# A change to a kernel

A Trainium2 kernel in raw Bass. Each change is traced through the code before it is run; then its result is given, and at the end why.

## The inputs

From the reference program:

~~~python
D_MODEL = 1024
BATCH = 1
SEQ = 256
DEPTH = 2
D_MIX = D_MODEL
D_FF = 2816
NSA_HEADS = 8
NSA_KV_GROUPS = 2
NSA_HEAD_DIM = 64
NSA_GROUP_SIZE = NSA_HEADS // NSA_KV_GROUPS
NSA_OUT = NSA_HEADS * NSA_HEAD_DIM
NSA_KV_DIM = NSA_KV_GROUPS * NSA_HEAD_DIM
CMP_BLOCK = 32
CMP_STRIDE = 16
SLC_BLOCK = 64
SLC_TOPK = 8
WINDOW = 512
Q_BLOCK = 128
POOL_WINDOWS = (2, 4, 8, 16)
POOL_GROUPS = 4
POOL_GROUP_DIM = 64
POOL_DIM = POOL_GROUPS * POOL_GROUP_DIM
GLA_HEADS = 4
GLA_KEY_DIM = 32
GLA_VAL_DIM = 64
GLA_GATE_RANK = 16
GLA_TAU = 16.0
GLA_CHUNK = 64
GLA_QK = GLA_HEADS * GLA_KEY_DIM
GLA_OUT = GLA_HEADS * GLA_VAL_DIM
IN_SPLITS = (NSA_OUT, NSA_KV_DIM, NSA_KV_DIM, NSA_KV_DIM, NSA_KV_DIM, NSA_KV_DIM, NSA_KV_DIM,
             3 * NSA_HEADS, POOL_DIM, GLA_QK, GLA_QK, GLA_OUT, GLA_GATE_RANK, GLA_OUT)
D_IN = NSA_OUT + 6 * NSA_KV_DIM + 3 * NSA_HEADS + POOL_DIM + 2 * GLA_QK + 2 * GLA_OUT + GLA_GATE_RANK
ALPHA = (2.0 * DEPTH) ** 0.25
LN_EPS = 1e-5
def setup_inputs(seed=0):
    out = dict(first_inputs(seed))
    for name, value in second_inputs(seed + 1).items():
        if name != "x":
            out[name + "_2"] = value
    return out
def setup_inputs(seed=0):
    import zlib
    import numpy as np
    out = dict(_drawn_inputs(seed))
    spreads = {}
    factors = {'gla_ba': 4.08, 'gla_norm_g': 3.192}
    for name, (base, spread) in spreads.items():
        noise = np.random.default_rng([zlib.crc32(name.encode()), seed]).standard_normal(out[name].shape)
        drawn = base * np.exp(spread * noise) if base else spread * noise
        out[name] = __import__('jax').numpy.asarray(drawn.astype(out[name].dtype))
    for name, factor in factors.items():
        out[name] = (out[name] * factor).astype(out[name].dtype)
    return out
~~~

## The kernel

This version passes the check below. Parts that the changes do not touch are left out, as marked.

~~~python
from contextlib import ExitStack
import math
import concourse.bass as bass
from concourse import mybir
F32 = mybir.dt.float32
F32R = mybir.dt.float32r
ALU = mybir.AluOpType
ACT = mybir.ActivationFunctionType
AX = mybir.AxisListType
P = 128
D = 1024
KT = D // P
SEQ = 256
TT = SEQ // P
# ... lines 15 to 23 left out
CW = 256
RAW = 5
SPLIT = 4
FF_STEPS = D_FF // CW
MLP_STEPS = D_FF_2 // CW
# ... lines 29 to 32 left out
class Signal:
    def __init__(self, ctx, nc, name, per):
        self.sem, self.per = ctx.enter_context(nc.semaphore(name)), per
# ... lines 36 to 45 left out
    def wait(self, n=None):
# ... lines 47 to 50 left out
def column_pieces(w, pieces):
    out, at = [], 0
    for c0, n in pieces:
# ... lines 54 to 65 left out
def gates_second(wi, gates, n):
    chunks = [column_pieces(wi, [(c, CW)]) for c in range(0, gates, CW)]
# ... lines 68 to 82 left out
FFN_ORDER, MLP_ORDER = ffn_order(), mlp_order()
# ... lines 84 to 86 left out
def mlstm_columns(kind, j):
    return (MLSTM_GATES, 16) if kind == "g" else ({"q": 0, "k": 512, "v": 1024, "o": 2048}[kind] + CW * j, CW)
def weight_plan(w):
    plan, start = [], {}
    for l in range(DEPTH):
        for j in range(2):
            if j == 1:
                start["mix", l] = len(plan)
                wi = w["w_in"][l]
                plan.append(column_pieces(wi, [(NSA_VS, P), (NSA_VW, P)]))
                plan.append(column_pieces(wi, [(POOL_U, 256)]))
                for f0 in (0, 128):
                    plan.append(column_pieces(wi, [(NSA_Q + f0, 64), (NSA_Q + f0 + 256, 64),
                                                   (NSA_Q + f0 + 64, 64), (NSA_Q + f0 + 320, 64)]))
                for c0 in (NSA_KC, NSA_VC):
                    plan.append(column_pieces(wi, [(c0, 64), (c0, 64), (c0 + 64, 64), (c0 + 64, 64)]))
                plan.append(column_pieces(wi, [(NSA_KS, P), (NSA_KW, P)]))
                plan.append(column_pieces(wi, [(GLA_Q, 256)]))
                plan.append(column_pieces(wi, [(GLA_K, P), (NSA_GATE, 24), (GLA_A, 16)]))
                plan.append(column_pieces(wi, [(GLA_V, 256)]))
                plan.append(column_pieces(wi, [(GLA_R, 256)]))
                start["mix_out", l] = len(plan)
                wo = w["w_out"][l]
                plan += [mixed_row_pieces(wo, 0), mixed_row_pieces(wo, 256), row_pieces(wo, 512), row_pieces(wo, 768)]
            start["ffn", l, j] = len(plan)
            wg, wu, wd = w["ffn_wg"][l, j], w["ffn_wu"][l, j], w["ffn_wd"][l, j]
            for kind, s in FFN_ORDER:
                plan.append(row_pieces(wd, s * CW) if kind == "rows" else column_pieces(wg if kind == "gate" else wu, [(s * CW, CW)]))
    for i in range(DEPTH_2):
        start["in", i] = len(plan)
        if i % 3 == 0:
            wi, wo = w["gdn_w_in_2"][i // 3], w["gdn_w_out_2"][i // 3]
            plan += gates_second(wi, GDN_QKV + GDN_Z, GDN_AB)
        elif i % 3 == 1:
            wi, wo = w["mlstm_w_in_2"][0], w["mlstm_w_out_2"][0]
            plan += [column_pieces(wi, [mlstm_columns(kind, j)]) for kind, j in ML_ORDER]
        else:
            wi, wo = w["diff_w_in_2"][0], w["diff_w_out_2"][0]
            plan += [column_pieces(wi, [(1024 * "qkv".index(kind) + CW * j, CW)]) for kind, j in DF_ORDER]
        start["out", i] = len(plan)
        plan += [row_pieces(wo, r) for r in range(0, D, CW)]
        start["mlp", i] = len(plan)
        w1, w2 = w["mlp_w1_2"][i], w["mlp_w2_2"][i]
        for kind, s in MLP_ORDER:
            plan.append(row_pieces(w2, s * CW) if kind == "rows" else column_pieces(w1, [(s * CW, CW)]))
    return plan, start
# ... lines 133 to 137 left out
CONST_AT = {}
_at = 0
for _name, _n in (("ident", P), ("upto", P), ("after", P), ("causal", 3 * P), ("cmp_mask", 2 * N_CMP), ("has_cmp", 2)):
    CONST_AT[_name] = (_at, _at + _n)
    _at += _n
N_CONST = _at
def shape_constants():
# ... lines 145 to 151 left out
    put("ident", s == t)
# ... lines 153 to 175 left out
    hidden = np.where(t // CHUNK <= s // CHUNK, 0.0, NEG)
    return {
        "const_main": c,
        "const_pool": pool.astype(np.float32),
        "const_levels": levels.reshape(P, -1),
        "const_heads": heads.astype(np.float32),
        "const_rope": np.ascontiguousarray(rope.reshape(P, -1), np.float32),
        "const_tri": (s <= t).astype(np.float32),
        "const_chunks": np.concatenate([hidden, np.zeros((P, P)), hidden], 1).astype(np.float32),
    }
def two_block_model(nc, w, out):
    plan, start = weight_plan(w)
# ... lines 188 to 194 stand in the diff
    def sb(name, shape, dt=F32):
        return ctx.enter_context(nc.sbuf_tensor(name, shape, dt))
    def signal(name, per):
        return Signal(ctx, nc, name, per)
    def semaphore(name):
        return ctx.enter_context(nc.semaphore(name))
    weights_at = -(-nc.sbuf_base // 32) * 32
    raw = sb("raw", [P, RAW, KT * CW])
    w_lo = nc.alloc_sbuf_tensor_at("w_lo", [P, RAW, KT * CW], F32R, offset=weights_at)
    w_hi = sb("w_hi", [P, SPLIT, KT * CW], F32R)
    x = sb("x", [P, TT, D])
    aT_hi = sb("aT_hi", [P, KT, SEQ], F32R)
    aT_lo = sb("aT_lo", [P, KT, SEQ], F32R)
    h_hi = sb("h_hi", [P, 4, 512], F32R)
    h_lo = sb("h_lo", [P, 4, 512], F32R)
    gb = sb("gb", [P, 2, D])
    NW = 10
    ws = [sb(f"ws{k}", [P, 2048]) for k in range(NW)]
    consts = sb("consts", [P, N_CONST])
    ones = sb("ones", [P, 1])
    small = sb("small", [P, 640])
    ps = ctx.enter_context(nc.psum_tensor("ps", [P, 8, 512], F32))
    c_at = {name: slice(a, b) for name, (a, b) in CONST_AT.items()}
    ident = consts[:, c_at["ident"]]
# ... lines 219 to 224 stand in the diff
    out_stored = semaphore("out_stored")
    gain_landed = semaphore("gain_landed")
    gate_act = semaphore("gate_activated")
    hid_made = semaphore("hidden_made")
    hid_turned = semaphore("hidden_turned")
    hid_hi = semaphore("hidden_hi_ready")
    hid_lo = semaphore("hidden_lo_ready")
    ln_var = signal("ln_variance", TT)
    ln_rstd = signal("ln_rstd", TT)
    y_bank = signal("y_bank_summed", 3)
    ln_done = signal("ln_done", TT)
    turned = signal("turned_by_pe", 2 * TT)
    aT_hi_set = signal("aT_hi_set", 2 * TT)
    aT_lo_set = signal("aT_lo_set", 2 * TT)
    act_chain = semaphore("act_chain")
    dve_chain = semaphore("dve_chain")
    pool_chain = semaphore("pool_chain")
# ... lines 242 to 249 left out
    def hi_slot(n):
        return w_hi[:, n % SPLIT, :]
    def lo_slot(n):
        return w_lo[:, n % RAW, :]
    def by_cols(slot):
        return slot.rearrange("p (k c) -> p k c", c=CW)
    def by_rows(slot):
        return slot.rearrange("p (r c) -> p r c", c=D)
    def used_part(slot, n):
        pieces = plan[n]
        if pieces[0][0] != "cols":
            return slot
        width = sum(p[2] for p in pieces)
        if width == CW:
            return slot
        return by_cols(slot)[:, :, 0:width]
    def load_chunk(sp, n):
        if n >= RAW:
            sp.wait_ge(weights_used, n - RAW + 1)
        slot = raw[:, n % RAW, :]
        for piece in plan[n]:
            if piece[0] == "half":
                _, g, r, src = piece
                dst = slot[64 * g:64 * g + 64, r * D:(r + 1) * D]
            elif piece[0] == "cols":
                _, at, size, src = piece
                dst = by_cols(slot)[:, :, at:at + size]
# ... lines 277 to 282 stand in the diff
        act.wait_ge(raw_landed[n % RAW], landed[n])
        if n >= SPLIT:
            act.wait_ge(weights_used, n - SPLIT + 1)
        nc.scalar.copy(used_part(hi_slot(n), n), used_part(raw[:, n % RAW, :], n)).then_inc(hi_ready, 1)
    def split_low(dve, n):
        if n >= n_chunks:
            return
        dve.wait_ge(hi_ready, n + 1)
        nc.vector.tensor_tensor(used_part(lo_slot(n), n), used_part(raw[:, n % RAW, :], n),
                                used_part(hi_slot(n), n).bitcast(F32), ALU.subtract).then_inc(lo_ready, 1)
    def product(pe, dst, l_hi, l_lo, r_hi, r_lo, start, stop):
        nc.tensor.matmul(dst, l_hi, r_hi, start=start, stop=False)
        nc.tensor.matmul(dst, l_hi, r_lo, start=False, stop=False)
        return nc.tensor.matmul(dst, l_lo, r_hi, start=False, stop=stop)
    def features_product(pe, n, bank, tiles=2, xpass=None, between=None):
        pe.wait_ge(lo_ready, n + 1)
        hi, lo = by_cols(hi_slot(n)), by_cols(lo_slot(n))
        for ft in range(tiles):
            if ft and between is not None:
                between()
            for k in range(KT):
                if xpass is not None and ft == 0 and k % 4 == 0:
                    pe.wait_ge(aT_lo_set.sem, aT_lo_set.count(xpass, 2 + k // 4))
                last = product(pe, ps[:, bank, ft * SEQ:(ft + 1) * SEQ], hi[:, k, ft * P:(ft + 1) * P],
                               lo[:, k, ft * P:(ft + 1) * P], aT_hi[:, k, :], aT_lo[:, k, :], k == 0, k == KT - 1)
        last.then_inc(weights_used, 1)
    def tokens_part(pe, n, bank, t, half, width=CW):
        hi, lo = by_cols(hi_slot(n)), by_cols(lo_slot(n))
        for k in range(4 * half, 4 * half + 4):
            last = product(pe, ps[:, bank, t * CW:t * CW + width], aT_hi[:, k, t * P:(t + 1) * P],
                           aT_lo[:, k, t * P:(t + 1) * P], hi[:, k, 0:width], lo[:, k, 0:width], k == 0, k == KT - 1)
        return last
    def tokens_product(pe, n, bank, width=CW):
        pe.wait_ge(lo_ready, n + 1)
        for t in range(TT):
            for half in range(2):
                last = tokens_part(pe, n, bank, t, half, width)
        last.then_inc(weights_used, 1)
    def open_stage(pe, n, edge):
# ... lines 322 to 327 stand in the diff
        pe.wait_ge(lo_ready, n + 2)
# ... lines 329 to 336 stand in the diff
        tokens_part(pe, n, 0, 1, 1).then_inc(weights_used, 1)
        tokens_part(pe, n + 1, 1, 1, 0)
        tokens_part(pe, n + 1, 1, 1, 1).then_inc(weights_used, 1)
    def last_rows(pe, chunks, turn):
        for b in range(4):
            t, c = b // 2, slice(b % 2 * 512, b % 2 * 512 + 512)
            for q, (n, l_hi, l_lo, wait) in enumerate(chunks):
                if b == 0:
                    wait()
                    pe.wait_ge(lo_ready, n + 1)
                hi = by_rows(hi_slot(n))
                lo = by_rows(lo_slot(n))
# ... lines 349 to 361 left out
    def rows_product(pe, n, l_hi, l_lo, first=False):
        pe.wait_ge(lo_ready, n + 1)
        hi = by_rows(hi_slot(n))
        lo = by_rows(lo_slot(n))
# ... lines 366 to 377 left out
    def turn_hidden(pe, hid, s, bank):
        pe.wait_ge(hid_made, hid + 1)
        h = hidden_buffer(s).rearrange("p (t c) -> p t c", t=TT)
        for ft in range(2):
            for t in range(TT):
                last = nc.tensor.transpose(ps[:, bank, ft * SEQ + t * P:ft * SEQ + (t + 1) * P], h[:, t, ft * P:(ft + 1) * P], ident)
        last.then_inc(hid_turned, 1)
    def turned_hidden_scalar(act, hid, n_turned, s, bank):
        act.wait_ge(hid_turned, n_turned)
        nc.scalar.copy(h_hi[:, s % 3, :], ps[:, bank, :]).then_inc(hid_hi, 1)
    def turned_hidden_vector(dve, hid, s, bank):
        dve.wait_ge(hid_hi, hid + 1)
        nc.vector.tensor_tensor(h_lo[:, s % 3, :], ps[:, bank, :], h_hi[:, s % 3, :].bitcast(F32), ALU.subtract).then_inc(hid_lo, 1)
# ... lines 391 to 393 left out
    def hidden_split(dve, hid, s):
# ... lines 395 to 397 left out
        nc.vector.tensor_tensor(h_lo[:, s % 3, :], hidden_buffer(s), h_hi[:, s % 3, :].bitcast(F32), ALU.subtract).then_inc(hid_lo, 1)
# ... lines 399 to 406 left out
    def ffn_tensor(pe, l, j, edge):
        n0, hid0 = start["ffn", l, j], hid_before["ffn", l, j]
        open_stage(pe, n0, edge)
        for u, (kind, s) in list(enumerate(FFN_ORDER))[2:-2]:
# ... lines 411 to 417 left out
        hidden_last_rows(pe, FFN_ORDER, n0, hid0, 3 * l + 2 * j)
    def ffn_scalar(act, l, j):
        n0, hid0 = start["ffn", l, j], hid_before["ffn", l, j]
        gate = [ws[0][:, 0:512], ws[0][:, 512:1024]]
        for u, (kind, s) in enumerate(FFN_ORDER):
            if (kind, s) == ("gate", 1):
                turned_hidden_scalar(act, hid0, turned_before["ffn", l, j] + 1, 0, 4)
            if 1 <= u < len(FFN_ORDER) - 1:
                split_high(act, n0 + u + 3)
# ... lines 427 to 431 left out
    def ffn_vector(dve, l, j):
        n0, hid0 = start["ffn", l, j], hid_before["ffn", l, j]
        gate = [ws[0][:, 0:512], ws[0][:, 512:1024]]
        for u, (kind, s) in enumerate(FFN_ORDER):
# ... lines 436 to 442 left out
            if 1 <= u < len(FFN_ORDER) - 1:
                split_low(dve, n0 + u + 3)
    def mlp_tensor(pe, i, edge):
        n0, hid0 = start["mlp", i], hid_before["mlp", i]
# ... lines 447 to 449 left out
        open_stage(pe, n0, edge)
# ... lines 451 to 458 left out
    def mlp_scalar(act, i):
        n0, hid0 = start["mlp", i], hid_before["mlp", i]
        gate = [ws[0][:, 512 * k:512 * k + 512] for k in range(3)]
        for u, (kind, s) in enumerate(MLP_ORDER):
# ... lines 463 to 465 left out
            if 1 <= u < len(MLP_ORDER) - 1:
                split_high(act, n0 + u + 3)
# ... lines 468 to 472 left out
    def mlp_vector(dve, i):
        n0, hid0 = start["mlp", i], hid_before["mlp", i]
        gate = [ws[0][:, 512 * k:512 * k + 512] for k in range(3)]
        for u, (kind, s) in enumerate(MLP_ORDER):
# ... lines 477 to 483 left out
            if 1 <= u < len(MLP_ORDER) - 1:
                split_low(dve, n0 + u + 3)
    def turn_tile(pe, edge, t):
        edge["ready"](pe, t)
        for half in range(2):
            turn_bank(pe, edge["src"], t, half, edge["scaled"] and t == 0)
    def turn_bank(pe, src, t, half, scaled=False):
        for q in range(4):
# ... lines 492 to 495 left out
            else:
                last = nc.tensor.transpose(o, tile, ident)
        last.then_inc(turned.sem, 1)
    def turned_scalar(act, xpass, t):
        for half in range(2):
            act.wait_ge(turned.sem, turned.count(xpass, 2 * t + half))
            nc.scalar.copy(aT_hi[:, 4 * half:4 * half + 4, t * P:(t + 1) * P],
                           ps[:, 4 + 2 * t + half, :].rearrange("p (q c) -> p q c", c=P)).then_inc(aT_hi_set.sem, 1)
    def turned_vector(dve, xpass, t, half):
        dve.wait_ge(aT_hi_set.sem, aT_hi_set.count(xpass, 2 * t + half))
        s = (slice(None), slice(4 * half, 4 * half + 4), slice(t * P, (t + 1) * P))
        nc.vector.tensor_tensor(aT_lo[s], ps[:, 4 + 2 * t + half, :].rearrange("p (q c) -> p q c", c=P),
                                aT_hi[s].bitcast(F32), ALU.subtract).then_inc(aT_lo_set.sem, 1)
# ... lines 509 to 517 left out
    def norm_scalar(act, q, xpass, n_last, pre):
        if pre is not None:
            x_squares(act, pre, 0)
        turned_scalar(act, xpass, 0)
        if pre is not None:
            x_squares(act, pre, 1)
        split_high(act, n_last + 3)
        turned_scalar(act, xpass, 1)
        split_high(act, n_last + 4)
    def norm_vector(dve, q, scale, xpass, n_last, pre):
# ... lines 528 to 536 left out
        def normed(t):
# ... lines 538 to 542 left out
            else:
                turned_vector(dve, xpass, 0, 1)
            ch.link(nc.vector.scalar_tensor_tensor(out=Z[:, t, :], in0=Z[:, t, :], scalar=mv[:, t, 0:1], in1=gb[:, 0, :],
                                                   op0=ALU.subtract, op1=ALU.mult))
# ... lines 547 to 561 left out
        turned_vector(dve, xpass, 0, 0)
# ... lines 563 to 566 left out
        for half in range(2):
            turned_vector(dve, xpass, 1, half)
        dve_steps[0] = ch.n
        for k in (3, 4):
            split_low(dve, n_last + k)
    def norm_pool(pool, q):
# ... lines 573 to 575 left out
        else:
            pool.wait_ge(hi_ready, 3)
# ... lines 578 to 673 left out
    def mix_pool(pool, l):
# ... lines 675 to 682 left out
        for v in range(2):
            load(cmp_pe[:, v, :], w["cmp_pe"][l, v].rearrange("(j r) d -> (r d) j", r=2))
        load(cmp_w2[:], w["cmp_w2"][l].rearrange("v i o -> i v o"))
        load(wa2[0:16, :], w["gla_wa2"][l])
        load(wa2[16:17, :], w["gla_ba"][l:l + 1, :])
        load(gla_g, w["gla_norm_g"][l:l + 1, :].to_broadcast([P, 256]))
        for r in range(2):
            load(pool_wt[64 * r:64 * r + 64, :, :], w["pool_w"][l].rearrange("(g r) c d -> r c g d", r=2)[r])
        load(pool_sc, w["pool_scale"][l].rearrange("(g p) -> p g", p=P))
        nc.gpsimd.memset(S_gla[:, 0, :], 0.0).then_inc(mix_set.sem, 1)
        nc.gpsimd.memset(ga_T, 1.0).then_inc(mix_set.sem, 1)
        pool.wait_ge(gla_ss.sem, gla_ss.count(l, 0))
        nc.gpsimd.tensor_tensor(rs_gla, ss_gla, mhalf[:, 0:8], ALU.pow).then_inc(gla_rs.sem, 1)
    def mix_tensor(pe, l, edge):
        n0 = start["mix", l]
        open_stage(pe, n0, edge)
        for m in range(2, 11):
            if m >= 8:
                pe.wait_ge(mix_act.sem, mix_act.count(l, m - 8))
            if m < 8:
                features_product(pe, n0 + m, m)
            else:
                tokens_product(pe, n0 + m, m - 8, 168 if m == 8 else CW)
        pe.wait_ge(mix_act.sem, mix_act.count(l, 6))
        pe.wait_ge(mix_dve.sem, mix_dve.count(l, 5))
        pe.wait_ge(mix_landed.sem, 16 * MIX_LOADS * (l + 1))
        pe.wait_ge(mix_set.sem, mix_set.count(l, 1))
        for t in range(TT):
            last = nc.tensor.transpose(ps[0:16, 1, t * P:(t + 1) * P], gka[:, t, 152:168], ident)
        last.then_inc(ga_turned.sem, 1)
# ... lines 713 to 741 left out
        for t in range(TT):
            s = slice(t * P, (t + 1) * P)
            nc.tensor.matmul(ps[:, 4, s], la[:, s], consts[:, c_at["upto"]], start=True, stop=True)
            last = nc.tensor.matmul(ps[:, 4, SEQ + t * P:SEQ + (t + 1) * P], consts[:, c_at["after"]], la[:, s],
# ... lines 746 to 782 left out
        for f in range(2):
            for t in range(TT):
                last = nc.tensor.transpose(ps[:, 4, f * SEQ + t * P:f * SEQ + (t + 1) * P],
                                           o_gla[:, t * 256 + f * P:t * 256 + (f + 1) * P], ident)
        last.then_inc(gla_turned.sem, 1)
        pe.wait_ge(mixT_lo.sem, mixT_lo.count(l, 1))
        def turned_over(e):
# ... lines 790 to 794 left out
            for b in range(2):
                for q in range(3):
                    nc.tensor.transpose(ps[:, 4 + b, q * P:(q + 1) * P], E[:, 384 * b + q * P:384 * b + (q + 1) * P], ident)
                last = nc.tensor.transpose(ps[0:N_CMP, 4 + b, 384:512], E[:, 768 + N_CMP * b:768 + N_CMP * (b + 1)], ident)
# ... lines 799 to 830 left out
    def mix_scalar(act, l):
        n0 = start["mix", l]
        dst = {0: cols(1, 1024, 1536), 1: cols(1, 1536, 2048), 2: cols(0, 0, 512), 3: cols(0, 512, 1024), 7: cols(0, 1536, 2048)}
        for m in range(11):
            if 1 <= m < 10:
                split_high(act, n0 + m + 3)
            if m in dst or m in (6, 10):
                act.wait_ge(weights_used, n0 + m + 1)
            if m == 6:
                nc.scalar.copy(k_sel[:, N_CMP:], ps[:, m, 0:SEQ])
                nc.scalar.copy(k_win, ps[:, m, SEQ:512]).then_inc(mix_act.sem, 1)
            if m in dst:
                nc.scalar.copy(dst[m], ps[:, m, :]).then_inc(mix_act.sem, 1)
# ... lines 844 to 848 left out
        nc.scalar.copy(ga_T[0:16, :], ps[0:16, 1, 0:SEQ]).then_inc(ga_set.sem, 1)
# ... lines 850 to 854 left out
        nc.scalar.copy(pooledT, ps[:, 2, :]).then_inc(pool_set.sem, 1)
# ... lines 856 to 867 left out
        nc.scalar.copy(aT_hi[:, 4:6, :], pool_y.rearrange("p (k s) -> p k s", s=SEQ)).then_inc(mixT_hi.sem, 1)
        act.wait_ge(inter.sem, inter.count(l, 0))
        nc.scalar.copy(o_gla, ps[:, 6, :]).then_inc(inter_set.sem, 1)
        act.wait_ge(gla_turned.sem, gla_turned.count(l, 0))
        nc.scalar.copy(aT_hi[:, 6:8, :], ps[:, 4, :].rearrange("p (k s) -> p k s", s=SEQ)).then_inc(mixT_hi.sem, 1)
# ... lines 873 to 879 left out
        def copies(e):
# ... lines 881 to 884 left out
            nc.scalar.copy(T[:, 0:768].rearrange("p (b s) -> p b s", b=2), ps[:, 4:6, 0:384]).then_inc(pT_act.sem, 1)
        for e in range(10):
            if e < 8:
                exps(e)
            if e == 1:
                split_high(act, n0 + 13)
            if 1 <= e <= 8:
                copies(e - 1)
            if e in (5, 9):
                act.wait_ge(summed.sem, summed.count(l, e - 2))
                a = 0 if e == 5 else 2
                nc.scalar.copy(aT_hi[:, a:a + 2, :], ps[:, 6 + a // 2, :].rearrange("p (k s) -> p k s", s=SEQ)).then_inc(mixT_hi.sem, 1)
        for r in range(3):
            split_high(act, start["mix_out", l] + r + 3)
    PART = [slice(0, P), slice(P, 384), slice(384, 384 + P), slice(384 + P, 768),
            slice(768, 768 + N_CMP), slice(768 + N_CMP, 768 + 2 * N_CMP)]
    def mix_vector(dve, l):
        n0 = start["mix", l]
        ch = Chain(dve, dve_chain)
        ch.n = dve_steps[0]
        for m in range(11):
            if 1 <= m < 10:
                split_low(dve, n0 + m + 3)
# ... lines 908 to 929 left out
        ch.link(nc.vector.tensor_tensor(gate[:, :, 2, :], gate[:, :, 2, :],
                                        consts[:, c_at["has_cmp"]].unsqueeze(1).to_broadcast([P, 8, 2]), ALU.mult))
        dve.wait_ge(la_ln.sem, la_ln.count(l, 0))
        nc.vector.scalar_tensor_tensor(out=la, in0=ps[:, 3, 0:SEQ], scalar=0.0, in1=absz, op0=ALU.min,
                                       op1=ALU.subtract).then_inc(la_set.sem, 1)
# ... lines 935 to 958 left out
        nc.vector.tensor_tensor(aT_lo[:, 4:6, :], pool_y.rearrange("p (k s) -> p k s", s=SEQ),
                                aT_hi[:, 4:6, :].bitcast(F32), ALU.subtract).then_inc(mixT_lo.sem, 1)
        nc.vector.memset(stat[:, 0, 18:24], 0.0).then_inc(qk_set.sem, 1)
        for t in range(TT):
            dve.wait_ge(at_done.sem, at_done.count(l, t))
            nc.vector.tensor_tensor(att[:, t, :].rearrange("p (h s) -> p h s", h=4),
                                    ps[:, 2 + t, :].rearrange("p (h s) -> p h s", h=4),
                                    consts[:, c_at["upto"]].unsqueeze(1).to_broadcast([P, 4, P]),
# ... lines 967 to 990 left out
        nc.vector.tensor_tensor(aT_lo[:, 6:8, :], ps[:, 4, :].rearrange("p (k s) -> p k s", s=SEQ),
                                aT_hi[:, 6:8, :].bitcast(F32), ALU.subtract).then_inc(mixT_lo.sem, 1)
        causal, cmpm = consts[:, c_at["causal"]], consts[:, c_at["cmp_mask"]]
# ... lines 994 to 1025 left out
        for e in range(10):
# ... lines 1027 to 1032 left out
            if e == 1:
                split_low(dve, n0 + 13)
            if e in (5, 9):
                a = 0 if e == 5 else 2
                dve.wait_ge(mixT_hi.sem, mixT_hi.count(l, 2 + a // 2))
                nc.vector.tensor_tensor(aT_lo[:, a:a + 2, :], ps[:, 6 + a // 2, :].rearrange("p (k s) -> p k s", s=SEQ),
                                        aT_hi[:, a:a + 2, :].bitcast(F32), ALU.subtract).then_inc(mixT_lo.sem, 1)
        dve_steps[0] = ch.n
        for r in range(3):
            split_low(dve, start["mix_out", l] + r + 3)
# ... lines 1043 to 1075 left out
    def token_factors(dve, q):
        dve.wait_ge(pre_rs.sem, pre_rs.count(q, 0))
        nc.vector.tensor_scalar(diag, ident, rs2[:, 0:1], None, ALU.mult).then_inc(pre_done.sem, 1)
# ... lines 1079 to 1095 left out
    def addnorm_scalar(act, a, xpass, n_last):
# ... lines 1097 to 1103 left out
        if following:
            turned_scalar(act, xpass, 0)
            x_squares(act, a + 1, 1)
            split_high(act, n_last + 3)
            turned_scalar(act, xpass, 1)
            split_high(act, n_last + 4)
    def addnorm_vector(dve, a, xpass, n_last):
# ... lines 1111 to 1136 left out
        if following:
            turned_vector(dve, xpass, 0, 0)
        added(1)
        if following:
            turned_vector(dve, xpass, 0, 1)
            scaled_x(dve, a + 1)
            for half in range(2):
                turned_vector(dve, xpass, 1, half)
            for k in (3, 4):
                split_low(dve, n_last + k)
# ... lines 1147 to 1161 left out
    m_landed = semaphore("mixer_parameters_landed")
    GROUPS = [2, 4, 4, 2]
    out_sq = semaphore("mixer_output_squares")
    out_ss = semaphore("mixer_head_squares")
    out_rs = semaphore("mixer_head_rsqrt")
    out_set = semaphore("mixer_output_set")
# ... lines 1168 to 1200 left out
        for e, (t, half) in enumerate(OUT_ORDER):
# ... lines 1202 to 1210 left out
    def out_scalar(act, i, xpass):
        for t in range(TT):
            turned_scalar(act, xpass, t)
        for r in range(3):
            split_high(act, start["out", i] + r + 3)
    def out_vector(dve, i, xpass):
        for t, half in OUT_ORDER:
            turned_vector(dve, xpass, t, half)
        for r in range(3):
            split_low(dve, start["out", i] + r + 3)
    def pair_turned_tensor(pe, i, j, bank, xpass):
        pe.wait_ge(out_set, group_count(i, j))
        for a in range(2):
            for t in range(TT):
                last = nc.tensor.transpose(ps[:, bank, a * SEQ + t * P:a * SEQ + (t + 1) * P], M4[:, t, 2 * j + a, :], ident)
        last.then_inc(turned.sem, 1)
    def pair_turned_scalar(act, j, bank, xpass):
        act.wait_ge(turned.sem, turned.count(xpass, j))
        nc.scalar.copy(h_hi[:, j, :], ps[:, bank, :]).then_inc(aT_hi_set.sem, 1)
    def pair_turned_vector(dve, j, bank, xpass):
        dve.wait_ge(aT_hi_set.sem, aT_hi_set.count(xpass, j))
        nc.vector.tensor_tensor(h_lo[:, j, :], ps[:, bank, :], h_hi[:, j, :].bitcast(F32), ALU.subtract).then_inc(aT_lo_set.sem, 1)
# ... lines 1233 to 1241 left out
    def mixer_sync(sp, i):
        def load(dst, src):
            sp.dma_start(dst, src).then_inc(m_landed, 16)
        for n in range(start["in", i], start["out", i] + 4):
            load_chunk(sp, n)
            if n == start["in", i] + 1:
                if i:
                    sp.wait_ge(out_set, group_count(i - 1, GROUPS[i - 1] - 1))
                else:
                    sp.wait_ge(ln_done.sem, ln_done.count(3 * DEPTH - 1, TT - 1))
# ... lines 1252 to 1256 left out
    def mixer_tensor(pe, i, xpass_out, edge):
        if i % 3 == 0:
            for t in range(TT):
                turn_tile(pe, edge, t)
            wait_turned(pe, edge["xpass"])
            gdn_tensor(pe, i)
            out_tensor(pe, i, xpass_out)
        else:
            (None, mlstm_tensor, diff_tensor)[i % 3](pe, i, xpass_out, edge)
# ... lines 1266 to 1322 left out
    def mlstm_tensor(pe, i, xpass, edge):
        n0 = start["in", i]
        def scores(h):
# ... lines 1326 to 1334 left out
            for t in range(TT):
                last = nc.tensor.matmul(ps[:, 5, t * P:(t + 1) * P], cgate[:, t, h:h + 1].to_broadcast([P, P]),
                                        ident, start=True, stop=True)
# ... lines 1338 to 1356 left out
        open_stage(pe, n0, edge)
        for u, (kind, j) in list(enumerate(ML_ORDER))[2:]:
# ... lines 1359 to 1361 left out
            else:
                tokens_product(pe, n0 + u, u % 2, 16 if kind == "g" else CW)
# ... lines 1364 to 1370 left out
    def weights_over(pe, h, turn):
# ... lines 1372 to 1375 left out
        for q in range(3):
            last = nc.tensor.transpose(ps[:, 6, q * P:(q + 1) * P], E[:, q * P:(q + 1) * P], ident)
# ... lines 1378 to 1393 left out
    def mlstm_scalar(act, i, ch, xpass):
        n0 = start["in", i]
        def projected(u, kind, j):
            act.wait_ge(weights_used, n0 + u + 1)
            b = u % 2
            if kind in "qk":
                c = 512 * j + (1024 if kind == "k" else 0)
                nc.scalar.copy(cols(0, c, c + 512), ps[:, b, :]).then_inc(ml_act.sem, 1)
            elif kind == "v":
                nc.scalar.copy(v8[:, :, CW * j:CW * (j + 1)], ps[:, b, :].rearrange("p (t c) -> p t c", t=TT)).then_inc(ml_act.sem, 1)
            else:
                nc.scalar.activation(og[:, :, CW * j:CW * (j + 1)], ps[:, b, :].rearrange("p (t c) -> p t c", t=TT), ACT.Tanh,
# ... lines 1406 to 1412 left out
        for u in range(16):
# ... lines 1414 to 1423 left out
            if u in ML_TURN:
# ... lines 1425 to 1428 left out
                nc.scalar.copy(head_turned(h), ps[:, 6, 0:384]).then_inc(pT_act.sem, 1)
# ... lines 1430 to 1436 left out
            if u:
                split_high(act, n0 + u + 3)
    def mlstm_vector(dve, i, ch, xpass):
        n0 = start["in", i]
        wait_params(dve, i)
        causal = consts[:, c_at["causal"]]
        def peaks(h):
# ... lines 1444 to 1451 left out
            nc.vector.tensor_tensor(st[:, 4:6], st[:, 2:4], Bsum[:, :, h], ALU.subtract).then_inc(peaked.sem, 1)
# ... lines 1453 to 1472 left out
        def pair_gate(j):
            c = slice(CW * j, CW * (j + 1))
            ml_projected(dve, ML_ORDER.index(("o", j)))
            ch.link(nc.vector.tensor_scalar(og[:, :, c], og[:, :, c], 0.5, 0.5, ALU.mult, ALU.add))
            ch.mark(nc.vector.tensor_tensor(og[:, :, c], og[:, :, c], ml_gain[:, c].unsqueeze(1).to_broadcast([P, TT, CW]), ALU.mult))
        for u in range(16):
# ... lines 1479 to 1500 left out
            if u == 4:
                dve.wait_ge(ml_ln.sem, 1)
                dve.wait_ge(ml_cap.sem, 1)
                nc.vector.scalar_tensor_tensor(out=lnf[:], in0=raw_g[:, :, 8:16], scalar=0.0, in1=absf[:], op0=ALU.min,
                                               op1=ALU.subtract).then_inc(ml_lf.sem, 1)
            if u == 4:
                dve.wait_ge(ml_B.sem, 1)
                ch.link(nc.vector.tensor_copy(Bsum[:], ps[:, 2, 0:16].rearrange("p (t h) -> p t h", h=HN)))
                nc.vector.tensor_tensor(cgate[:], raw_g[:, :, 0:8], ps[:, 2, 0:16].rearrange("p (t h) -> p t h", h=HN),
                                        ALU.subtract).then_inc(ml_c.sem, 1)
            if u < 13 and ML_ORDER[u][0] == "o":
                pair_gate(ML_ORDER[u][1])
            if u:
                split_low(dve, n0 + u + 3)
# ... lines 1515 to 1542 left out
    def diff_tensor(pe, i, xpass, edge):
        n0 = start["in", i]
# ... lines 1545 to 1554 left out
        def queries_keys(j):
# ... lines 1556 to 1560 left out
            for v in range(2):
                for a in range(2):
                    for t in range(TT):
                        last = nc.tensor.transpose(ps[:, 2 + v, a * SEQ + t * P:a * SEQ + (t + 1) * P],
                                                   qk_tok[:, j % 2, t, v, a * P:(a + 1) * P], ident)
# ... lines 1566 to 1589 left out
        open_stage(pe, n0, edge)
# ... lines 1591 to 1600 left out
    def diff_scalar(act, i, ch, xpass):
        n0 = start["in", i]
        def projected(u, kind, j):
            act.wait_ge(weights_used, n0 + u + 1)
            dst = v8[:, :, CW * j:CW * (j + 1)] if kind == "v" else qk_tok[:, j % 2, :, "qk".index(kind), :]
            nc.scalar.copy(dst, ps[:, u % 2, :].rearrange("p (t c) -> p t c", t=TT)).then_inc(df_act.sem, 1)
# ... lines 1607 to 1613 left out
        def values_copied(h):
            act.wait_ge(summed.sem, summed.count(3, h))
            nc.scalar.copy(M4[:, :, h, :], values_half(h).rearrange("p (t v) -> p t v", t=TT)).then_inc(taken.sem, 1)
        act.wait_ge(df_lam.sem, 1)
        nc.scalar.activation(lam[:, 2:4], lam[:, 0:2], ACT.Exp).then_inc(df_lexp.sem, 1)
        for u in range(15):
# ... lines 1620 to 1623 left out
            if u in DF_TURN:
# ... lines 1625 to 1628 left out
                nc.scalar.copy(head_turned(h), ps[:, 6, 0:384]).then_inc(pT_act.sem, 1)
# ... lines 1630 to 1635 left out
            if u in DF_QK:
                for v in range(2):
                    j = DF_QK[u]
                    act.wait_ge(df_turned.sem, df_turned.count(0, 2 * j + v))
                    nc.scalar.copy((qT8, kT8)[v][:, 2 * j:2 * j + 2, :],
# ... lines 1641 to 1646 left out
            if u:
                split_high(act, n0 + u + 3)
    DIFF_PART = [slice(0, P), slice(P, 384), slice(384, 512), slice(512, 768)]
    def diff_vector(dve, i, ch, xpass):
        n0 = start["in", i]
# ... lines 1652 to 1658 left out
        def rotate(j):
# ... lines 1660 to 1665 left out
            ch.mark(nc.vector.tensor_tensor(x1, rt[:, 0], rt[:, 1], ALU.subtract))
# ... lines 1667 to 1694 left out
        ch.link(nc.vector.tensor_tensor(lam[:, 4:5], lam[:, 3:4], lam[:, 2:3], ALU.subtract))
        ch.link(nc.vector.tensor_scalar(lam[:, 5:6], lam[:, 4:5], LAMBDA_INIT, None, ALU.subtract))
        for u in range(15):
# ... lines 1698 to 1712 left out
            if u:
                split_low(dve, n0 + u + 3)
# ... lines 1715 to 1765 left out
    def gdn_tensor(pe, i):
        j, n0 = i // 3, start["in", i]
        wait_params(pe, i)
        nc.tensor.transpose(ps[:, 7, 0:96], conv_rows, ident[0:96, 0:96]).then_inc(gd_cwT.sem, 1)
        upto, after = consts[:, c_at["upto"]], consts[:, c_at["after"]]
        for m in range(1, 17):
# ... lines 1772 to 1787 left out
            if m == 12:
                for u, (t, half) in enumerate(UNITS):
                    for q in range(4):
                        last = nc.tensor.transpose(ps[:, 4 + u, q * P:(q + 1) * P], g_kT[:, 4 * half + q, t * P:(t + 1) * P], ident)
                    last.then_inc(gd_kt.sem, 1)
            if m == 15:
                pe.wait_ge(gd_silu.sem, gd_silu.count(j, 11))
                for u, (t, half) in enumerate(UNITS):
                    pe.wait_ge(gd_kc.sem, gd_kc.count(j, u))
                    for q in range(4):
                        last = nc.tensor.transpose(ps[:, 4 + u, q * P:(q + 1) * P], g_vT[:, 4 * half + q, t * P:(t + 1) * P], ident)
                    last.then_inc(gd_vt.sem, 1)
            if m == 16:
                pe.wait_ge(gd_kb.sem, gd_kb.count(j, 3))
                pe.wait_ge(gd_vc.sem, gd_vc.count(j, 3))
                for b in range(4):
                    for a in range(2):
                        for t in range(TT):
                            last = nc.tensor.transpose(ps[:, 4 + b, a * SEQ + t * P:a * SEQ + (t + 1) * P], g_kb[:, t, 2 * b + a, :], ident)
# ... lines 1807 to 1830 left out
        for u, (t, half) in enumerate(UNITS):
# ... lines 1832 to 1837 left out
        for u, (t, half) in enumerate(UNITS):
# ... lines 1839 to 1843 left out
        for v in range(LEVELS):
            for u, (t, half) in enumerate(UNITS):
# ... lines 1846 to 1849 left out
                for q in range(4):
                    h = 4 * half + q
                    last = nc.tensor.matmul(ps[:, u, q * P:(q + 1) * P], g_A[:, t, h, :], g_T[:, t, h, :] if v else ident,
                                            start=True, stop=True)
                last.then_inc(inv_y.sem, 1)
            for u, (t, half) in enumerate(UNITS):
                pe.wait_ge(inv_ys.sem, inv_ys.count(j, 4 * v + u))
                for q in range(4):
# ... lines 1858 to 1860 left out
                    last = nc.tensor.matmul(ps[:, 4 + u, q * P:(q + 1) * P], g_Y[:, t, h, :], g_TT[:, t, h, :] if v else ident,
                                            start=True, stop=True)
                last.then_inc(inv_z.sem, 1)
        for u, (t, half) in enumerate(UNITS):
# ... lines 1865 to 1907 left out
    def gdn_scalar(act, i, ch, xpass):
        j, n0 = i // 3, start["in", i]
# ... lines 1910 to 1915 left out
        for m in range(1, 17):
            if m > 1:
                split_high(act, n0 + m + 3)
# ... lines 1919 to 1929 left out
            if m == 1:
                split_high(act, n0 + 4)
# ... lines 1932 to 1953 left out
            if m == 12:
                for u, (t, half) in enumerate(UNITS):
                    act.wait_ge(gd_kt.sem, gd_kt.count(j, u))
                    nc.scalar.copy(g_k[:, t, 4 * half:4 * half + 4, :], ps[:, 4 + u, :].rearrange("p (h v) -> p h v", v=P)).then_inc(gd_kc.sem, 1)
            if m == 15:
                for b in range(4):
                    act.wait_ge(gd_kbt.sem, gd_kbt.count(j, b))
                    nc.scalar.copy(g_kbT[:, 2 * b:2 * b + 2, :], ps[:, 4 + b, :].rearrange("p (a s) -> p a s", a=2)).then_inc(gd_kbc.sem, 1)
        for u, (t, half) in enumerate(UNITS):
            act.wait_ge(gd_val.sem, gd_val.count(j, u))
            nc.scalar.copy(g_value[:, t, 4 * half:4 * half + 4, :], ps[:, u, :].rearrange("p (h v) -> p h v", v=P)).then_inc(gd_vals.sem, 1)
# ... lines 1965 to 1968 left out
    def gdn_vector(dve, i, ch, xpass):
        j, n0 = i // 3, start["in", i]
        upto = consts[:, c_at["upto"]]
# ... lines 1972 to 1978 left out
        for m in range(1, 17):
            if m > 1:
                split_low(dve, n0 + m + 3)
# ... lines 1982 to 1994 left out
            if m == 1:
                split_low(dve, n0 + 4)
# ... lines 1997 to 2008 left out
            if m in (4, 5):
                for u, (t, half) in list(enumerate(UNITS))[2 * m - 8:2 * m - 6]:
                    dve.wait_ge(gd_rows.sem, gd_rows.count(j, u))
                    for q in range(4):
                        h = 4 * half + q
                        last = nc.vector.tensor_scalar(g_dec[:, t, h, :], ps[:, 4 + u, q * P:(q + 1) * P], g_gc[:, t, h:h + 1],
                                                       0.0, ALU.subtract, ALU.min)
# ... lines 2016 to 2045 left out
        for u, (t, half) in enumerate(UNITS):
# ... lines 2047 to 2051 left out
        for u, (t, half) in enumerate(UNITS):
# ... lines 2053 to 2059 left out
        for v in range(LEVELS):
# ... lines 2061 to 2068 left out
            for u, (t, half) in enumerate(UNITS):
                hs = slice(4 * half, 4 * half + 4)
                if v == 0:
                    dve.wait_ge(inv_ys.sem, inv_ys.count(j, u))
                    ch.mark(nc.vector.tensor_tensor(g_T[:, t, hs, :], bc(ident), g_Y[:, t, hs, :], ALU.subtract))
                dve.wait_ge(inv_z.sem, inv_z.count(j, 4 * v + u))
                if 0 < v < LEVELS - 1:
                    ch.mark(nc.vector.tensor_tensor(g_T[:, t, hs, :], g_T[:, t, hs, :], ps[:, u, :].rearrange("p (h v) -> p h v", v=P),
                                                    ALU.subtract))
                nc.vector.tensor_tensor(g_TT[:, t, hs, :], g_TT[:, t, hs, :] if v else bc(ident),
                                        ps[:, 4 + u, :].rearrange("p (h v) -> p h v", v=P), ALU.subtract).then_inc(inv_t.sem, 1)
# ... lines 2080 to 2090 left out
        for u, (t, half) in enumerate(UNITS):
# ... lines 2092 to 2098 left out
        for c in range(4):
            t, r = c // 2, slice(64 * (c % 2), 64 * (c % 2) + 64)
            val = g_value[r, t, :, :].rearrange("p h v -> p (h v)")
            if c:
# ... lines 2103 to 2105 left out
                nc.vector.tensor_tensor(val, val, pair(0, r), ALU.subtract).then_inc(gd_vn.sem, 1)
# ... lines 2107 to 2138 left out
    def order_of_stages():
        st, xp, q = [], 0, 0
        edge = opening_edge()
        for l in range(DEPTH):
            for j in range(2):
                if j == 1:
                    st.append(("mix", l, edge))
                    xp += 1
                    st.append(("norm", q, 1.0, xp, start["mix_out", l] + 3, None))
                    edge = norm_edge(q, xp)
                    q += 1
                st.append(("ffn", l, j, edge))
                final = l == DEPTH - 1 and j == 1
                xp += 1
                st.append(("norm", q, 0.5, xp, start["ffn", l, j] + len(FFN_ORDER) - 1, 0 if final else None))
                edge = prenorm_edge(0, xp) if final else norm_edge(q, xp)
                q += 1
        for i in range(DEPTH_2):
            xp += 1
            st.append(("mixer", i, xp, edge))
            xp += 1
            st.append(("addnorm", 2 * i, xp, start["out", i] + 3))
            edge = prenorm_edge(2 * i + 1, xp)
            st.append(("mlp", i, edge))
            xp = None if i == DEPTH_2 - 1 else xp + 1
            st.append(("addnorm", 2 * i + 1, xp, start["mlp", i] + len(MLP_ORDER) - 1))
            edge = prenorm_edge(2 * i + 2, xp)
        return st
    dve_steps, act_steps, pool_steps = [0], [0], [0]
    ST = order_of_stages()
    block = ctx.enter_context(nc.Block())
# ... lines 2170 to 2182 stand in the diff
                for n in range(n0, n0 + len(MLP_ORDER)):
                    load_chunk(sp, n)
            elif st[0] == "mix":
                for n in range(start["mix", st[1]], start["mix_out", st[1]] + 4):
                    load_chunk(sp, n)
            elif st[0] == "mixer":
                mixer_sync(sp, st[1])
        sp.wait_ge(add_done.sem, add_done.count(2 * DEPTH_2 - 1, TT - 1))
        sp.dma_start(out[0].rearrange("(t p) d -> p t d", p=P), x[:]).then_inc(out_stored, 16)
        sp.wait_ge(out_stored, 16)
    @block.gpsimd
    def _(pool):
        nc.gpsimd.memset(mhalf, -0.5).then_inc(pool_chain, 1)
        nc.gpsimd.memset(eps_d, RMS_EPS).then_inc(pool_chain, 1)
        pool.wait_ge(pool_chain, 2)
        pool_steps[0] = 2
        for st in ST:
            if st[0] == "norm":
                norm_pool(pool, st[1])
            elif st[0] == "mix":
                mix_pool(pool, st[1])
            elif st[0] == "addnorm":
                addnorm_pool(pool, st[1])
            elif st[0] == "mixer":
# ... lines 2207 to 2216 stand in the diff
            elif st[0] == "norm":
                _, q, _, xpass, n_last, pre = st
                norm_scalar(act, q, xpass, n_last, pre)
            elif st[0] == "mix":
                mix_scalar(act, st[1])
            elif st[0] == "addnorm":
                addnorm_scalar(act, st[1], st[2], st[3])
            elif st[0] == "mlp":
                mlp_scalar(act, st[1])
            elif st[0] == "mixer":
                mixer_scalar(act, st[1], st[2])
# ... lines 2228 to 2238 stand in the diff
            elif st[0] == "norm":
                _, q, scale, xpass, n_last, pre = st
                norm_vector(dve, q, scale, xpass, n_last, pre)
            elif st[0] == "mix":
                mix_vector(dve, st[1])
            elif st[0] == "addnorm":
                addnorm_vector(dve, st[1], st[2], st[3])
            elif st[0] == "mlp":
                mlp_vector(dve, st[1])
            elif st[0] == "mixer":
                mixer_vector(dve, st[1], st[2])
    @block.tensor
    def _(pe):
        pe.wait_ge(consts_landed, 16)
        for st in ST:
            if st[0] == "ffn":
                ffn_tensor(pe, st[1], st[2], st[3])
            elif st[0] == "mix":
                mix_tensor(pe, st[1], st[2])
            elif st[0] == "mlp":
                mlp_tensor(pe, st[1], st[2])
            elif st[0] == "mixer":
                mixer_tensor(pe, st[1], st[2], st[3])
    ctx.close()
_INS = [
    "x", "ln_g", "ln_b", "ffn_wg", "ffn_wu", "ffn_wd", "w_in", "w_out", "cmp_pe", "cmp_w1", "cmp_w2", "pool_w",
    "pool_scale", "gla_wa2", "gla_ba", "gla_norm_g", "norm_g_2", "mlp_w1_2", "mlp_w2_2", "gdn_w_in_2",
    "gdn_conv_2", "gdn_a_log_2", "gdn_dt_bias_2", "gdn_norm_g_2", "gdn_w_out_2", "mlstm_w_in_2",
    "mlstm_gate_b_2", "mlstm_norm_g_2", "mlstm_w_out_2", "diff_w_in_2", "diff_lambda_2", "diff_norm_g_2",
# ... lines 2268 to 2284 left out
~~~

## The check

Each version is built for the chip and then run in the instruction-level simulator with its race detector on. The run must end, and the outputs must be finite and agree with the reference within bounds. A version can fail by a data race, a semaphore race, a deadlock, NaN or inf, wrong values, a read of memory that it has not written, or a refusal by the build. The simulator fills memory that was never written with NaN and refuses most reads of bytes that still belong to an earlier tile.

## Change 1, to the kernel above

~~~diff
--- before.py
+++ after.py
@@ -188,7 +188,7 @@
     n_chunks = len(plan)
     landed, total = [], [0] * RAW
     for n, pieces in enumerate(plan):
-        total[n % RAW] += 16 * len(pieces)
+        total[n % RAW] += 16 * (2 if n < TT else len(pieces))
         landed.append(total[n % RAW])
     ctx = ExitStack()
     ctx.enter_context(nc.allow_non_contiguous_dma(reason="small transposed parameters"))
@@ -219,6 +219,8 @@
     raw_landed = [semaphore(f"raw_landed{s}") for s in range(RAW)]
     hi_ready = semaphore("hi_ready")
     lo_ready = semaphore("lo_ready")
+    first_hi = semaphore("first_halves_hi_ready")
+    first_lo = semaphore("first_halves_lo_ready")
     weights_used = semaphore("weights_used")
     x_landed = [semaphore(f"x_landed{t}") for t in range(TT)]
     consts_landed = semaphore("consts_landed")
@@ -277,6 +279,18 @@
             else:
                 dst, src = by_rows(slot), piece[3]
             sp.dma_start(dst, src).then_inc(raw_landed[n % RAW], 16)
+    def load_half(sp, n, half):
+        k = slice(4 * half, 4 * half + 4)
+        sp.dma_start(by_cols(raw[:, n, :])[:, k, :], plan[n][0][3][:, k, :]).then_inc(raw_landed[n], 16)
+    def half_part(slot, half):
+        return slot[:, half * KT // 2 * CW:(half + 1) * KT // 2 * CW]
+    def split_high_half(act, n, half):
+        act.wait_ge(raw_landed[n], 16 * (half + 1))
+        nc.scalar.copy(half_part(hi_slot(n), half), half_part(raw[:, n, :], half)).then_inc((first_hi, hi_ready)[half], 1)
+    def split_low_half(dve, n, half):
+        dve.wait_ge((first_hi, hi_ready)[half], n + 1)
+        nc.vector.tensor_tensor(half_part(lo_slot(n), half), half_part(raw[:, n, :], half), half_part(hi_slot(n), half).bitcast(F32),
+                                ALU.subtract).then_inc((first_lo, lo_ready)[half], 1)
     def split_high(act, n):
         if n >= n_chunks:
             return
@@ -322,6 +336,16 @@
         src, xpass = edge["src"], edge["xpass"]
         turned_set = lambda e: pe.wait_ge(aT_lo_set.sem, aT_lo_set.count(xpass, e))
         turn_tile(pe, edge, 0)
+        if n == 0:
+            for m in range(2):
+                for half in range(2):
+                    if m == 0:
+                        turned_set(half)
+                    pe.wait_ge((first_lo, lo_ready)[half], m + 1)
+                    tokens_part(pe, m, m, 0, half)
+            turn_tile(pe, edge, 1)
+            open_second(pe, n, turned_set)
+            return
         turned_set(0)
         pe.wait_ge(lo_ready, n + 1)
         tokens_part(pe, n, 0, 0, 0)
@@ -329,8 +353,10 @@
         tokens_part(pe, n + 1, 1, 0, 0)
         turned_set(1)
         tokens_part(pe, n, 0, 0, 1)
+        turn_tile(pe, edge, 1)
         tokens_part(pe, n + 1, 1, 0, 1)
-        turn_tile(pe, edge, 1)
+        open_second(pe, n, turned_set)
+    def open_second(pe, n, turned_set):
         turned_set(2)
         tokens_part(pe, n, 0, 1, 0)
         turned_set(3)
@@ -2170,13 +2196,17 @@
     @block.sync
     def _(sp):
         sp.dma_start(x[:, 0, :], w["x"][0, 0:P, :]).then_inc(x_landed[0], 16)
-        sp.dma_start(consts[:], w["const_main"]).then_inc(consts_landed, 16)
-        load_chunk(sp, 0)
+        sp.dma_start(ident, w["const_main"][:, c_at["ident"]]).then_inc(consts_landed, 16)
+        for n in range(2):
+            for half in range(2):
+                load_half(sp, n, half)
         sp.dma_start(x[:, 1, :], w["x"][0, P:SEQ, :]).then_inc(x_landed[1], 16)
+        load_chunk(sp, 2)
+        sp.dma_start(consts[:, P:], w["const_main"][:, P:]).then_inc(consts_landed, 16)
         for st in ST:
             if st[0] == "ffn":
                 n0 = start["ffn", st[1], st[2]]
-                for n in range(max(n0, 1), n0 + len(FFN_ORDER)):
+                for n in range(max(n0, 3), n0 + len(FFN_ORDER)):
                     load_chunk(sp, n)
             elif st[0] == "mlp":
                 n0 = start["mlp", st[1]]
@@ -2207,10 +2237,13 @@
                 mixer_pool(pool, st[1])
     @block.scalar
     def _(act):
-        for t in range(TT):
-            turned_scalar(act, 0, t)
-            for n in (2 * t, 2 * t + 1):
-                split_high(act, n)
+        turned_scalar(act, 0, 0)
+        for n in range(2):
+            for half in range(2):
+                split_high_half(act, n, half)
+        turned_scalar(act, 0, 1)
+        for n in (2, 3):
+            split_high(act, n)
         for st in ST:
             if st[0] == "ffn":
                 ffn_scalar(act, st[1], st[2])
@@ -2228,11 +2261,15 @@
     @block.vector
     def _(dve):
         nc.vector.memset(ones[:], 1.0)
-        for t in range(TT):
+        for half in range(2):
+            turned_vector(dve, 0, 0, half)
+        for n in range(2):
             for half in range(2):
-                turned_vector(dve, 0, t, half)
-            for n in (2 * t, 2 * t + 1):
-                split_low(dve, n)
+                split_low_half(dve, n, half)
+        for half in range(2):
+            turned_vector(dve, 0, 1, half)
+        for n in (2, 3):
+            split_low(dve, n)
         for st in ST:
             if st[0] == "ffn":
                 ffn_vector(dve, st[1], st[2])
~~~

### Trace

1. The diff, hunk by hunk.
 - Landing table: chunks 0 and 1 (`n < TT`, TT = 2) now count 32 on `raw_landed[0]` and `raw_landed[1]`.
 - Two new semaphores, `first_hi` and `first_lo`.
 - New helpers `load_half`, `half_part`, `split_high_half` and `split_low_half`, on `raw`, `w_hi` and `w_lo`.
 - `open_stage`: a new branch for n == 0. For every other stage `turn_tile(pe, edge, 1)` moves ahead of one `tokens_part`. The tail moves to `open_second`. PSUM banks 0, 1 and the turn banks 4 to 7.
 - Sync: the constants DMA is split into `ident` and `consts[:, P:]`, both on `consts_landed`. Chunks 0 and 1 load by halves, chunk 2 loads early, and the ffn loop starts at 3.
 - Scalar and vector preambles are reordered around the half splits.

2. Landing totals. Before, chunk 0 had one column piece and counted 16. Now `load_half(sp, 0, 0)` and `load_half(sp, 0, 1)` each `.then_inc(raw_landed[n], 16)`, giving 32. Chunk 5 uses slot 0, and `landed[5]` is 32 + 16 = 48 for one piece. Its real increments also reach 48. Slot 1 with chunk 6 is the same. Chunk 2 still counts 16 on `raw_landed[2]`. The loop `range(max(n0, 3), ...)` begins at 3 for the first stage and leaves later stages alone, so each chunk is loaded once. The totals agree.

3. Shapes of the halves. `half * KT // 2 * CW` is 0 for half 0 and 1024 for half 1. The ends are 1024 and 2048, and a slot is KT * CW = 2048 wide. `by_cols(raw[:, n, :])[:, 4*half:4*half+4, :]` covers the same 4 * 256 = 1024 elements. The source is `plan[n][0][3][:, k, :]`, the entry that `load_chunk` passes as `src` for "cols". Each half has 128 partitions. The shapes match.

4. Aliasing. `w_lo` is placed at `weights_at`, where `raw` also begins, so the low part overwrites raw in place. Does the subtract on half 0 touch bytes that are still landing for half 1? Output columns 0 to 1023 are disjoint from 1024 to 2047. The scalar read of half 0 is ordered before the overwrite by `first_hi`, and that of half 1 by `hi_ready`. This closes, provided that the scalar wait really proves the right half landed.

5. That wait. For n = 0 the scalar engine does `act.wait_ge(raw_landed[n], 16 * (half + 1))`, so half 0 waits for 16 and half 1 for 32. The sync engine issues both half DMAs back to back:
 `for half in range(2): load_half(sp, n, half)`
 Nothing lies between them: no wait on the sync engine and no wait for the first half's completion. Both are in flight on `raw_landed[0]`.
 Does reaching 16 prove that half 0 landed? The Trainium skill's DMA page says that completion is not FIFO per issuing engine, that a DMA's 16 comes from engines which finish independently, and that two DMAs in flight sharing a semaphore can let the earlier wait pass early. Here 9 engines of half 0 and 7 of half 1 make 16 while 7 engines' shares of half 0 are missing. The copy of columns 0 to 1023 would then read bytes still being written.
 No other wait covers the gap: the preceding `turned_scalar(act, 0, 0)` depends on x tile 0 and `ident`, not on the weights. The suspicion stands. The same occurs for `raw_landed[1]`. The half-1 waits at 32 are sound, because 32 is the full total until chunk 5. Chunk 5 is held by `sp.wait_ge(weights_used, 1)`, which follows PE work depending on both halves.

6. The passing code on the same point. `landed[n]` was the running total on the slot up to and including all pieces of chunk n, so every scalar wait asked for the full total outstanding on that slot. `x_landed` has one semaphore per tile. The intermediate wait is new with this change.

7. Constants. `ident` is columns 0 to P of `consts`, since it is the first entry of `CONST_AT`. Its DMA and the later `consts[:, P:]` DMA both add 16 to `consts_landed`. PE does `pe.wait_ge(consts_landed, 16)`. The second DMA is issued after the first with no completion wait between, so the 16 can be a mixture of both. That is the same fault as step 5. The sync stream issues five more DMAs between them (four halves and x tile 1) and chunk 2, which makes a mixture unlikely in time but orders nothing.

8. Who waits for the remaining constants? In the printed lines no wait for `consts_landed` at 32 is added. PE later reads `consts[:, c_at["upto"]]` and `consts[:, c_at["after"]]` in `mix_tensor`, and the vector engine reads "has_cmp", "upto" and "causal". The PE wait at 16 does not cover these bytes. Left-out lines may hold other waits on this semaphore, but the diff adds none. So there is also a read in the mix stage that no printed wait on `consts_landed` covers, met much later than step 5 and in practice finding landed data.

9. Ready counts on the split path. `first_hi` gets 1 for chunk 0 and 2 for chunk 1; `hi_ready` gets 1 and 2 from the half-1 copies, then chunk 2 makes 3. `split_low(dve, 2)` waits for 3, `norm_pool` waits `hi_ready` 3, and both are met. Vector: `first_lo` 1, 2 and `lo_ready` 1, 2 alike. PE at n == 0 waits (first_lo 1), (lo_ready 1), (first_lo 2), (lo_ready 2), in the order in which the vector engine makes them. Each of these semaphores has one producing engine working in order, so its counts are unambiguous.

10. Deadlock. Scalar: turned tile 0, four halves, turned tile 1, chunks 2 and 3. PE finishes tile 0's products before turning tile 1, and needs only the halves, which come first on scalar and vector. Vector handles tile 0's turn before the halves and tile 1's turn after. `split_high(3)` has n < SPLIT, so no wait on use; chunk 3 is loaded by the ffn loop without a wait, as 3 < RAW. No cycle appears.

11. `open_stage` accumulation. At n == 0, bank 0 receives m = 0 with k 0..3 (start at k == 0), then k 4..7 (stop at k == 7); bank 1 then receives m = 1 likewise. Tile 1's groups start in columns 256 to 511 later, after tile 0's groups closed, so clearing the bits loses nothing. For other n the `turn_tile` moved one part earlier writes banks 6 and 7, while `tokens_part(pe, n + 1, 1, 0, 1)` writes bank 1. Those turns are held by `edge["ready"]`, whose body is left out. The norm scalar stream needs only `split_high(n_last + 3)` first, whose use wait is `weights_used >= n_last`, satisfied by earlier chunks. This closes.

12. Weighing. Values, shapes and progress are right if DMAs happen to land in issue order. The earliest faults are waits at 16 on semaphores that two in-flight DMAs both raise: `consts_landed` on PE, and `raw_landed[0]` and `raw_landed[1]` on the scalar engine. They are present in the structure on every schedule, and a race detector should report a wait that different increments can meet. The read of the remaining constants, with no wait of its own, ranks behind, as a later doubt. The expected first failure is a semaphore race.

Verdict before the run: it fails with a semaphore race (chance of passing: 7 in 100).

### Result

The version failed with a semaphore race.

~~~text
SemaphoreRace: PE (I-7248) waits for semaphore $112 consts_landed >= 16, which can be met by SP (I-54) (incremented it to 16) and also by SP (I-61) (incremented it to 32): on hardware the wait may pass after either.
~~~

## Trying a fix

Step 7 found it: I-54 is the `ident` DMA, I-61 the `consts[:, P:]` DMA, both on `consts_landed`, and I-7248 is PE's wait for 16. Step 5's half-0 waits share the slip, and step 8's remainder gets its own wait; separate semaphores supply both.

~~~diff
--- before.py
+++ after.py
@@ -189,5 +189,5 @@
     landed, total = [], [0] * RAW
     for n, pieces in enumerate(plan):
-        total[n % RAW] += 16 * (2 if n < TT else len(pieces))
+        total[n % RAW] += 16 * len(pieces)
         landed.append(total[n % RAW])
     ctx = ExitStack()
@@ -225,4 +225,6 @@
     x_landed = [semaphore(f"x_landed{t}") for t in range(TT)]
     consts_landed = semaphore("consts_landed")
+    ident_landed = semaphore("ident_landed")
+    first_landed = [semaphore(f"first_half_landed{n}") for n in range(2)]
     out_stored = semaphore("out_stored")
     gain_landed = semaphore("gain_landed")
@@ -282,9 +284,9 @@
     def load_half(sp, n, half):
         k = slice(4 * half, 4 * half + 4)
-        sp.dma_start(by_cols(raw[:, n, :])[:, k, :], plan[n][0][3][:, k, :]).then_inc(raw_landed[n], 16)
+        sp.dma_start(by_cols(raw[:, n, :])[:, k, :], plan[n][0][3][:, k, :]).then_inc((first_landed, raw_landed)[half][n], 16)
     def half_part(slot, half):
         return slot[:, half * KT // 2 * CW:(half + 1) * KT // 2 * CW]
     def split_high_half(act, n, half):
-        act.wait_ge(raw_landed[n], 16 * (half + 1))
+        act.wait_ge((first_landed, raw_landed)[half][n], 16)
         nc.scalar.copy(half_part(hi_slot(n), half), half_part(raw[:, n, :], half)).then_inc((first_hi, hi_ready)[half], 1)
     def split_low_half(dve, n, half):
@@ -344,4 +346,5 @@
                     pe.wait_ge((first_lo, lo_ready)[half], m + 1)
                     tokens_part(pe, m, m, 0, half)
+            pe.wait_ge(consts_landed, 16)
             turn_tile(pe, edge, 1)
             open_second(pe, n, turned_set)
@@ -2197,5 +2200,5 @@
     def _(sp):
         sp.dma_start(x[:, 0, :], w["x"][0, 0:P, :]).then_inc(x_landed[0], 16)
-        sp.dma_start(ident, w["const_main"][:, c_at["ident"]]).then_inc(consts_landed, 16)
+        sp.dma_start(ident, w["const_main"][:, c_at["ident"]]).then_inc(ident_landed, 16)
         for n in range(2):
             for half in range(2):
@@ -2287,5 +2290,5 @@
     @block.tensor
     def _(pe):
-        pe.wait_ge(consts_landed, 16)
+        pe.wait_ge(ident_landed, 16)
         for st in ST:
             if st[0] == "ffn":
~~~

Each wait at 16 now counts one DMA. Chunks 0 and 1 return to 16 on `raw_landed`, so chunks 5 and 6 wait for 32, which their increments reach. PE's wait for the remaining constants precedes tile 1's turn, which scalar and vector await, so later readers are ordered. Sync issues that DMA without a wait, so no deadlock arises. Three more semaphores could exceed a limit, and left-out lines may hide another fault; a pass is likely. Chance of passing: 86 in 100.

The patched version passed the check.

The run confirms that the reported race is gone and that the build accepts three more semaphores; the patched version was not run on a chip. The patch cures the fault and keeps the half loads. Its wait for the remaining constants makes tile 1's first turn wait for bytes which the turn does not read, so that overlap is given up; the start of `mix_tensor` is another place. The forecast's 32 for chunks 5 and 6 assumes one piece each, a guess at left-out lines. No hunk was tested alone.

## Why change 1 failed

The message names the wait and the two DMAs that can meet it, and the Trainium skill's DMA page gives the rule: a DMA's 16 arrives from engines that finish independently, and two DMAs in flight on one semaphore can fill a count together. The increments of `consts[:, P:]` are ordered neither after PE's wait nor after those of the `ident` DMA. A wait at 16 therefore does not prove that `ident` landed. In the passing kernel a single DMA fed that count.

A chip could be harmed: a mixed 16 lets PE transpose with an incomplete identity. How often that happens is not run.

The trace in hindsight. The forecast before the run was right. Step 7 names the reported wait and both DMAs; step 5 supplies the rule. The result settles the doubt about `consts_landed`. The message does not report the half loads on `raw_landed` (step 5) or the later constants without a wait (step 8), so no run shows either of them as a failure. The patched version has neither: `first_landed` takes the first halves, and PE waits on `consts_landed` before it turns tile 1 in the first stage. Step 11 closed the moved `turn_tile` on `edge["ready"]`, whose body is left out; the patched version keeps that move. Step 8 allowed for left-out waits.

To carry over. When several DMAs raise one semaphore, check for every wait that each increment it does not count is ordered after the wait or after the increments that it does count. When one DMA is split into several, check also that each later reader of the remaining part is ordered after its landing.
